# A change to a kernel

A Trainium2 kernel in Tile. Each change is traced through the code before it is run; then its result is given, and at the end why.

## The inputs

From the reference program:

~~~python
D_MODEL = 1024
BATCH = 1
SEQ = 512
DEPTH = 1
GRID_W = 64
D_MIX = D_MODEL
EPS = 1e-6
CONV_W = 256
CONV_K = 3
NA_HEADS = 4
NA_DH = 64
NA_W = NA_HEADS * NA_DH
NA_KH = 8
NA_KW = 16
GDN_HEADS = 4
GDN_DK = 128
GDN_DV = 128
GDN_W = GDN_HEADS * GDN_DV
GDN_CONV_K = 3
GDN_CHUNK = 64
GDN_QKV = 2 * GDN_HEADS * GDN_DK + GDN_W
IN_SPLITS = (CONV_W, CONV_W, CONV_W, NA_W, NA_W, NA_W, GDN_QKV, GDN_W, 2 * GDN_HEADS, 2 * GDN_HEADS)
D_IN = 3 * CONV_W + 3 * NA_W + GDN_QKV + GDN_W + 4 * GDN_HEADS
N_GROUPS = 4
EXPERTS_PER_GROUP = 8
N_EXPERTS = N_GROUPS * EXPERTS_PER_GROUP
TOP_K = 2
D_EXPERT = 512
MOE_BLOCK = 256
CHUNK = 64
HEAD_DIM = 64
N_HEADS_FOX = 8
N_HEADS_CHUNK = 8
WIDTH_FOX = N_HEADS_FOX * HEAD_DIM
WIDTH_CHUNK = N_HEADS_CHUNK * HEAD_DIM
LEFT_CHUNKS = 8
BAND_CHUNKS = LEFT_CHUNKS + 1
REL_CLIP = 128
Q_BLOCK = 128
D_FF = 2816
CONV_WIDTH = 3
LN_EPS = 1e-5
N_MOD = 6
PROJ_COLS = sum(PROJ_SIZES)
_drawn_inputs = setup_inputs
def setup_inputs(seed=0):
    out = dict(first_inputs(seed))
    for name, value in second_inputs(seed + 1).items():
        if name != "x":
            out[name + "_2"] = value
    return out
def setup_inputs(seed=0):
    import zlib
    import numpy as np
    out = dict(_drawn_inputs(seed))
    spreads = {}
    factors = {'norm_mix_w': 4.857,
     'norm_ffn_w': 15.078,
     'na_rpb': 50.373,
     'gdn_a_log': 2.99,
     'gdn_norm_w': 41.841,
     'router_group_b': 64.0,
     'router_expert_b': 64.0,
     'rel_bias_2': 5.837,
     'conv_b_2': 8.0,
     'b_ada_2': 6.537,
     'ln1_b_2': 5.416,
     'ln2_b_2': 5.681}
    for name, (base, spread) in spreads.items():
        noise = np.random.default_rng([zlib.crc32(name.encode()), seed]).standard_normal(out[name].shape)
        drawn = base * np.exp(spread * noise) if base else spread * noise
        out[name] = __import__('jax').numpy.asarray(drawn.astype(out[name].dtype))
    for name, factor in factors.items():
        out[name] = (out[name] * factor).astype(out[name].dtype)
    return out
~~~

## The kernel

This version passes the check below. Parts that the changes do not touch are left out, as marked.

~~~python
import math
from contextlib import ExitStack, contextmanager
import concourse.bass as bass
import concourse.tile as tile
from concourse import bass_utils, mybir
from concourse._compat import with_exitstack
F32 = mybir.dt.float32
F32R = mybir.dt.float32r
BF16 = mybir.dt.bfloat16
I32 = mybir.dt.int32
AF = mybir.ActivationFunctionType
OP = mybir.AluOpType
AX = mybir.AxisListType
P = 128
T = 512
D = 1024
KT = D // P
NTT = T // P
NEG = -1.0e30
CAP = 64
NE = 32
NS, NS2, NS3 = 3, 5, 2
XLAG = 2
NPRE = 4
NOV = 2
NSG = NE - NPRE - NOV
NB = NSG + 2 * NOV
# ... lines 28 to 34 stand in the diff
          3: [(1, 0, 1, 0), (1, 1, 1, 1), (1, 1, 1, 1)],
          1: [(1, 1, 0, 4)]}
SEQ1 = ("S0 B0 S1 M0 B1 R0 S2 M1 C0 s s B2 R1 S3 M2 C1 s s B3 R2 " + "a " * 9 + "M3 C2 R3 C3 s s s s " + "A b " * 9 + "B d " * 9 +
        "w " + "D " * 9)
W2A = (8, 9, 10)
SHARE = 3
WB = 4
LEAD = 12.0
LA = 4
AE = (0, 0, 1, 1)
QB, PTB, NCB = 12, 4, 4
NR = T // CAP - 1
# ... lines 47 to 56 left out
def order_tiles(spec):
    c, out = {}, []
    for ch in spec:
        i = c[ch] = c.get(ch, -1) + 1
        out.append(("g", "kqv".index(ch), i) if ch in "kqv" else ("c", i // 3, i % 3) if ch == "c" else (ch, i, 0))
# ... lines 62 to 65 left out
for _name, _w in (("c", 8), ("c2", 8), ("nmix", 8), ("nffn", 8), ("bada", 48), ("bada2", 48), ("conva", 6),
# ... lines 67 to 79 left out
class Plan:
    def __init__(self):
        self.st, self.now, self.at = [], 0.0, {}
    def add(self, prio, gen, after=0.0):
        self.st.append([prio, len(self.st), self.now + after, gen, ()])
        self.st.sort(key=lambda s: s[:2])
    def done(self, name, after=0.0):
        self.at[name] = self.now + after
    def run(self):
        while self.st:
            best, soon = None, 1e9
            for s in self.st:
                if any(n not in self.at for n in s[4]):
                    continue
                r = max([s[2]] + [self.at[n] for n in s[4]])
# ... lines 95 to 98 left out
            if best is None:
# ... lines 100 to 102 left out
            c = next(best[3], None)
            if c is None:
                self.st.remove(best)
            elif isinstance(c[0], str):
# ... lines 107 to 110 left out
def run_all(*gens):
    for g in gens:
        for _ in g:
            pass
@with_exitstack
def kernel_body(ctx: ExitStack, tc: tile.TileContext, a: dict, out, dbg=None, stop=99):
    nc = tc.nc
    PSUM = bass.MemoryType.PSUM
    def open_pool(name, stack=None, **kw):
        s = ExitStack() if stack is None else stack
# ... lines 121 to 127 left out
    def nm(s):
        uid[0] += 1
        return f"{s}_{uid[0]}"
    def bank():
        return ps.tile([P, 512], F32, tag="b", name=nm("b"))
    def wtile(src, pool=None, tag="ws"):
        kw = {"xs": {"bufs": 2}, "kg": {"bufs": 1}, "we": {"bufs": NE4}}.get(tag, {})
        t = (pool or stream).tile([P, 2048], F32, tag=tag, name=nm(tag), **kw)
        n = 1
        for x in src.shape[1:]:
            n *= x
        v = t[:, :n]
        if len(src.shape) == 4:
            v = v.rearrange("p (a b c) -> p a b c", a=src.shape[1], b=src.shape[2])
        elif len(src.shape) == 3:
            v = v.rearrange("p (a b) -> p a b", a=src.shape[1])
        nc.sync.dma_start(v, src)
        return v
    def mm(o, l, r, start, stop):
        nc.tensor.matmul(o, l, r, start=start, stop=stop)
    def stt(o, i0, s, i1, op0, op1, **kw):
        return nc.vector.scalar_tensor_tensor(o, i0, s, i1, op0=op0, op1=op1, **kw)
    def tt(o, i0, i1, op, eng=None):
        (eng or nc.vector).tensor_tensor(o, i0, i1, op)
    def ts_(o, i0, s1, s2, op0, op1=None, eng=None):
        if op1 is None:
            (eng or nc.vector).tensor_scalar(o, i0, s1, None, op0=op0)
        else:
            (eng or nc.vector).tensor_scalar(o, i0, s1, s2, op0=op0, op1=op1)
    def f32v(x):
        return x.bitcast(F32)
    ENG = (mybir.EngineType.PE, mybir.EngineType.DVE, mybir.EngineType.Activation)
    def order(i, before):
        tc.add_manual_dep(i, before.name, mybir.DependencyInfo(mybir.DependencyClass.NoSync, mybir.DependencyReason.DATA),
                          reason="order of issue")
    @contextmanager
    def in_order(chain=True, ENG=ENG):
        traced = nc.cur_bb.bb.instructions
        last = traced[-1]
        yield
        n = next(k for k in reversed(range(len(traced))) if traced[k] is last) + 1
        prev = {}
        for i in reversed(traced[:n]):
            if i.engine in ENG and i.engine not in prev:
                prev[i.engine] = i
                if len(prev) == len(ENG):
                    break
        for i in traced[n:]:
            if i.engine in ENG:
                if i.engine in prev:
                    order(i, prev[i.engine])
                if chain:
                    prev[i.engine] = i
    def dump(name, ap):
        if dbg is not None:
            dbg(name, ap)
    NT8 = range(KT)
# ... lines 185 to 193 left out
    def col(n, i=None, w=1):
        s, e = _COLS[n]
        return cols[:, s:e] if i is None else cols[:, s + i:s + i + w]
# ... lines 197 to 204 left out
    def row_dram(colv, n, pool, scale=1.0):
        tp = bank()
        nc.tensor.transpose(tp[0:n, 0:colv.shape[0]], colv, ident)
# ... lines 208 to 212 left out
    class QSum:
        def __init__(self, n):
            self.o, self.i, self.n = bank(), 0, n
# ... lines 216 to 230 left out
    class RunSum:
        def __init__(self, pool, n):
            self.acc = pool.tile([P, T], F32, name=nm("acc"))
            self.prev, self.i, self.n = None, 0, n
        def add(self, t):
            self.i += 1
            if self.i == self.n:
                self.last = t
            elif self.i == 2:
                tt(self.acc, self.prev, t, OP.add, nc.gpsimd)
            elif self.i > 2:
                tt(self.acc, self.acc, t, OP.add, nc.gpsimd)
            self.prev = t
        def cols(self):
            return tok_cols([self.acc, self.last])
    def square(pool, t):
        s_ = pool.tile([P, T], F32, tag="sq", name=nm("sq"), bufs=3)
        nc.scalar.activation(s_, t, AF.Square)
        return s_
    def rsqrt(o, i, scale, eps):
        ts_(o, i, scale, eps, OP.mult, OP.add)
        nc.scalar.activation(o, o, AF.Sqrt)
        nc.vector.reciprocal(o, o)
    def rsqrt_n(o, i, scale, eps):
        x = small.tile(list(o.shape), F32, tag="nrx", name=nm("nrx"))
        t = small.tile(list(o.shape), F32, tag="nrt", name=nm("nrt"))
        ts_(x, i, scale, eps, OP.mult, OP.add)
        ts_(o.bitcast(I32), x.bitcast(I32), -0.5, float(0x5f3759df), OP.mult, OP.add)
        for _ in range(3):
# ... lines 260 to 262 left out
    def split(hi, lo, src, leng=None):
        nc.scalar.copy(hi, src)
        tt(lo, src, f32v(hi), OP.subtract, leng)
    class Act:
        def __init__(self, pool, n, tag, bufs):
            self.hi, self.lo = [], []
            for _ in range(n):
                self.hi.append(pool.tile([P, T], F32R, tag=tag, name=nm(tag), bufs=bufs))
                self.lo.append(pool.tile([P, T], F32R, tag=tag, name=nm(tag), bufs=bufs))
    def wsplit(pool, src, shape, bufs, leng=None):
        wh = pool.tile([P] + list(shape), F32R, tag="wh", name=nm("wh"), bufs=bufs)
        wl = pool.tile([P] + list(shape), F32R, tag="wl", name=nm("wl"), bufs=bufs)
        split(wh, wl, src, leng)
# ... lines 276 to 290 left out
    def proj_N(o, act, wh, wl, k, n):
        for j in range(NTT):
            s = slice(j * P, (j + 1) * P)
# ... lines 294 to 296 left out
    def log1p_exp_neg_abs(o, y, pool, tag):
        sh = list(y.shape)
# ... lines 299 to 301 left out
        ts_(t2, t1, 2.0, None, OP.add)
# ... lines 303 to 305 left out
        ts_(t3, t2, 1.0 / 17, 1.0 / 15, OP.mult, OP.add)
        for n in (13, 11, 9, 7, 5, 3, 1):
            tt(t3, t3, t2, OP.mult)
            ts_(t3, t3, 1.0 / n, None, OP.add)
# ... lines 310 to 312 left out
    def c2(name, shape=(P, T), dt=F32):
        return CN.tile(list(shape), dt, tag="t2", name=nm(name), bufs=8)
    def c4(name, shape, dt=F32R):
        return c4p[1].tile(list(shape), dt, tag="w4", name=nm(name), bufs=2 * NW)
    def csplit(src, shape, leng=None):
        wh, wl = c4("wh", shape), c4("wl", shape)
        split(wh, wl, src, leng)
# ... lines 320 to 334 left out
    def ada(pool, wname, mod, b, w=None):
        w = wtile(a[wname][b]) if w is None else w
# ... lines 337 to 358 left out
    class Heap:
        @staticmethod
        def tile(shape, dt, tag=None, name=None, bufs=None):
            return ht(tag or name, dt)
# ... lines 363 to 373 left out
    def begin_front():
# ... lines 375 to 380 left out
        def ada_dma(b):
            ada_w[b] = wtile(a["wada"][b])
# ... lines 383 to 394 left out
        def slab_split(i):
            for m in range(2):
                w0[m, i] = [ht("w0", F32R).rearrange("p (k f) -> p k f", k=4) for _ in range(2)]
# ... lines 398 to 408 left out
        for k in NT8:
# ... lines 410 to 437 left out
        for j in NT8:
# ... lines 439 to 473 left out
            ada_next.append((wn_, md, b, wtile(a[wn_][b]) if wn_ != "c2" else None))
# ... lines 475 to 477 left out
        for _ in range(n):
# ... lines 479 to 494 left out
    def nat_out():
# ... lines 496 to 504 left out
        for jp in range(2):
            nv = ht("nv").rearrange("p (j f) -> p j f", j=2)
            for i in range(2):
                src = nvd[:, 16 * (2 * jp + i):16 * (2 * jp + i) + 16, :].rearrange("r c f -> c r f")
# ... lines 509 to 535 left out
        nc.scalar.activation(o, src, AF.Copy, scale=taps[1])
# ... lines 537 to 597 left out
    def na_units():
# ... lines 599 to 601 left out
        def finish(x):
# ... lines 603 to 611 left out
            for t in range(t0, t1 + 1):
                d_, s_ = PT[t][:, (i - first[t]) * P:(i - first[t] + 1) * P], tp[:, (t - t0) * P:(t - t0 + 1) * P]
# ... lines 614 to 635 left out
        for h in range(4):
# ... lines 637 to 639 left out
            PT = [ht("PT") for _ in range(4)]
            for i in range(4):
# ... lines 642 to 652 left out
                pend.append((h, i, t0, t1, sp, den, PT))
# ... lines 654 to 665 left out
    hs = [{} for _ in range(4)]
# ... lines 667 to 679 left out
    def prep(h):
        C = hs[h]
# ... lines 682 to 692 left out
        gm = [ht4("gm") for _ in range(2)]
# ... lines 694 to 696 left out
        for d, r in ((0, "LE"), (1, "LT")):
# ... lines 698 to 702 left out
            dd.append(dec)
# ... lines 704 to 707 left out
        dd.append(ht4("dec"))
# ... lines 709 to 721 left out
        for r in range(15, 0, -1):
# ... lines 723 to 725 left out
            tt(X[:, 0:r, r:16], X[:, 0:r, r:16], v, OP.subtract, nc.gpsimd)
# ... lines 727 to 729 left out
        for j, x in enumerate((X, XT)):
            i_ = nc.sync.dma_start(blocks16(xd[h % 2][j]), x)
            order(i_.ins, st["dma"])
# ... lines 733 to 743 left out
    def levels(h):
        C = hs[h]
        for n in ("L16", "L32", "L64"):
            bt = []
            for d in range(2):
# ... lines 749 to 753 left out
                bt.append(BT)
                yield 0.94, L_A * d
            for d in range(2):
# ... lines 757 to 761 left out
                tt(x, x, o.rearrange("p (c j) -> p c j", c=4), OP.subtract)
# ... lines 763 to 771 left out
        C["Y"] = [C["X"][0], C["XT"][1]]
        del C["G"], C["X"], C["XT"]
        plan.done("L%d" % h)
    def scan(h):
        C = hs[h]
        Y = C["Y"]
# ... lines 778 to 781 left out
        for step in range(4):
            W = []
            for d in range(2):
# ... lines 785 to 796 left out
                W.append((d, c, q_, rhs))
            yield 0.46, L_S
            V = []
            for d, c, q_, rhs in W:
                mm(q_[1], Y[d][:, c], rhs, True, True)
# ... lines 802 to 806 left out
                V.append(vw)
            yield 0.46, L_S
            for (d, c, q_, _), vw in zip(W, V):
                Sn = None
                if step < 3:
                    kd = F1.tile([P, P], F32, tag="kd", name=nm("kd"), bufs=2)
                    ts_(kd, kn[h][:, c], ekd[:, d, c, h:h + 1], 0.0, OP.mult, OP.add, nc.gpsimd)
# ... lines 814 to 842 left out
    def norm(h):
# ... lines 844 to 849 left out
        yg[h] = c2("yg")
        stt(yg[h], tp, col("gnorm"), zs[h], OP.mult, OP.mult)
        yield 0.94, 0.0
    def chain(*gs):
        for g_ in gs:
            yield from g_
# ... lines 856 to 864 left out
    def kqv(kind, h, o):
# ... lines 866 to 869 left out
        if nat is not None:
# ... lines 871 to 873 left out
    def dense():
        nat_out()
        for m, (t, x, y) in enumerate(TILES):
# ... lines 877 to 898 left out
            if m == len(TILES) - 2:
                st["wo"] = wtile(a["w_outT"][0])
# ... lines 901 to 904 left out
            elif t == "c":
                post_conv(x, y, o)
            elif t == "z":
# ... lines 908 to 910 left out
            elif t == "g":
# ... lines 912 to 916 left out
    def na_all():
        yield from need("m%d" % ORD.rindex("n"))
        yield 0.0, 2.0
        for _ in na_units():
            yield 1.5, L_NA
    with in_order(False, (mybir.EngineType.SP,)):
# ... lines 923 to 926 left out
        plan.run()
# ... lines 928 to 933 left out
    moe = ExitStack()
    stream2 = moe.enter_context(tc.tile_pool(name="stream2", bufs=NS2, reuse_waits="tile"))
    moe, M = open_pool("moe", moe)
# ... lines 937 to 940 left out
    class C2:
        @staticmethod
        def tile(shape, dt, tag=None, name=None, bufs=None):
            return c2(tag or name, shape, dt)
    K = M.tile([P, 2, NTT], F32, name="K")
    ud = dpool.tile([T, D], F32, name="ud")
    yd = dpool.tile([2 * T, D], F32, name="yd")
    rt = M.tile([P, NTT, 2, 9], BF16, name="rt")
    tokr = M.tile([P, T], F32, name="tokr")
    nc.sync.dma_start(tokr, a["tokr"].broadcast_to([P, T]))
    nc.scalar.copy(rt[:, :, :, 0:3], col("rt").rearrange("p (j i n) -> p j i n", j=NTT, i=2))
    olist = M.tile([P, P], F32, name="olist")
    oint = M.tile([P, 2, P], I32, name="oint")
    G2 = M.tile([P, D], F32, name="G2")
    pat = M.tile([P, 256], F32, name="pat")
    nc.sync.dma_start(pat, a["pat"].broadcast_to([P, 256]))
# ... lines 957 to 961 left out
    codes = M0.tile([P, NR + 2, NE], F32, name="codes")
    nc.sync.dma_start(codes.rearrange("p r e -> p (r e)"), a["codes"].broadcast_to([P, (NR + 2) * NE]))
    xt = [M.tile([P, 4, T], F32, tag="xs", name=nm("xt"), bufs=2) for _ in range(2)]
    for k in range(0, KT, 2):
        nc.sync.dma_start(xt[k // 4][:, k % 4:k % 4 + 2], a["xT"][:, k:k + 2])
    xt = [xt[k // 4][:, k % 4] for k in NT8]
# ... lines 968 to 975 left out
    def x1_turn(m):
# ... lines 977 to 979 left out
        for jp in range(2):
            src = tp[:, jp * 256:jp * 256 + 256].rearrange("p (j f) -> p j f", j=2)
            d_ = xb[:, 2 * jp:2 * jp + 2, m * P:(m + 1) * P]
            if jp or m >= KT - XLAG:
                nc.scalar.copy(d_, src)
            else:
                nc.vector.tensor_copy(d_, src)
    def rows_out(m0_, m1_):
        nc.sync.dma_start(ud.rearrange("(j p) f -> p j f", p=P)[:, :, m0_ * P:m1_ * P], xb[:, :, m0_ * P:m1_ * P])
    for m in range(KT + XLAG):
        if m < KT:
            if m % 2 == 0:
                w = st["wo"] if m == 0 else wtile(a["w_outT"][m // 2])
# ... lines 993 to 996 left out
        if m == 0:
            with in_order(False):
# ... lines 999 to 1002 left out
                for k in NT8:
# ... lines 1004 to 1026 left out
    def parts(n, x):
        r_ = small.tile([P, NTT, 2], F32, tag="prt", name=nm("prt"))
        for i in range(3):
            nc.gpsimd.tensor_copy(rt[:, :, :, n + i], r_ if i else x)
            if i < 2:
                tt(r_, r_ if i else x, rt[:, :, :, n + i], OP.subtract, nc.gpsimd)
    pls = c2("pls")
# ... lines 1034 to 1043 left out
    parts(3, rs[:, :, None].to_broadcast([P, NTT, 2]))
    dump("lg", lg)
    def s3(n, w=1, pool=M0):
        return pool.tile([P, NTT, w], F32, name=nm(n))
    def bcl(x, w):
        return x.to_broadcast([P, NTT, w])
    def first_max(vals, w, mx, oh):
        nc.vector.tensor_reduce(mx[:, :, 0], vals, axis=AX.X, op=OP.max)
        t = s3("fm", w)
        idx = s3("ix")
        io = row("iota")[:, None, :w].to_broadcast([P, NTT, w])
        tt(t, vals, bcl(mx, w), OP.is_lt)
        stt(t, t, 1000.0, io, OP.mult, OP.add)
# ... lines 1057 to 1063 stand in the diff
    ts_(pen, og, 1.0, -NEG, OP.subtract, OP.mult)
    tt(el.rearrange("p j (q e) -> p (j q) e", q=4), lg[:, :, 4:36].rearrange("p j (q e) -> p j q e", q=4),
       pen.rearrange("p j q -> p (j q)")[:, :, None].to_broadcast([P, NTT * 4, 8]), OP.add)
    m1, m2 = s3("m1"), s3("m2")
    A1, A2 = s3("A1", 32), s3("A2", 32)
    first_max(el, 32, m1, A1)
    stt(el, A1, 3.0 * NEG, el, OP.mult, OP.add)
    first_max(el, 32, m2, A2)
    Ab = M0.tile([P, NTT, 32], BF16, name="Ab")
    tt(Ab, A1, A2, OP.add)
    ltb = M0.tile([P, P], BF16, name="ltb")
# ... lines 1075 to 1084 left out
    key = s3("key", 32)
    tt(key, pr_[:, :128].rearrange("p (j e) -> p j e", j=NTT),
       row("e512")[:, None, :].to_broadcast([P, NTT, 32]), OP.add)
    for i, A in enumerate((A1, A2)):
        t = s3("kt", 32)
        tt(t, key, A, OP.mult)
        nc.vector.tensor_reduce(K[:, i, :], t, axis=AX.X, op=OP.add)
    def group(p0):
        sl = c2("slots", (P, 256))
        tt(sl.rearrange("p (b s) -> p b s", b=4), olist[:, p0:p0 + 4][:, :, None].to_broadcast([P, 4, CAP]),
           pat[:, None, 0:CAP].to_broadcast([P, 4, CAP]), OP.add)
        return make_xs(sl, 1 if p0 == NSG + 2 else 2)
    ya.close()
    c4p[0].close()
    ex_, EX = open_pool("ex", side="right")
    xg = [EX.tile([P, D], F32, name="xg%d" % h) for h in range(2)]
# ... lines 1101 to 1118 stand in the diff
                ts_(oh_[i][:, j, :w], slots[:, :w], K[:, i, j:j + 1], None, OP.is_equal)
        yield
        b = bank()[:, :2 * n].rearrange("p (h n) -> p h n", h=2)
        for h in range(nh):
            for j in range(NTT):
                for i in range(2):
                    mm(b[:, h], oh_[i][:, j, h * P:(h + 1) * P], rt[:, j, i, :n], j == 0 and i == 0, j == NTT - 1 and i == 1)
        sc = small.tile([P, 3, 2], F32, tag="sc", name=nm("sc"))
        e = small.tile([P, 2], F32, tag="se", name=nm("se"), bufs=2)
        gi = small.tile([P, 2], I32, tag="gi", name=nm("gi"), bufs=2)
        ri = M.tile([P, 2], I32, tag="ri", name=nm("ri"), bufs=3)
        dg = M.tile([P, 2, P], F32, tag="dg", name=nm("dg"), bufs=1)
        nc.vector.tensor_reduce(sc[:, 0, :nh], b[:, :nh, 0:2], axis=AX.X, op=OP.add)
        ts_(e[:, :nh], sc[:, 0, :nh], 0.0, 4096.0, OP.is_equal, OP.mult)
        stt(gi[:, :nh], sc[:, 0, :nh], -1.0, e[:, :nh], OP.add, OP.add)
        for h in range(nh):
            nc.gpsimd.indirect_dma_start(out=xg[h][:np_], out_offset=None, in_=ud[:, :],
                                         in_offset=bass.IndirectOffsetOnAxis(ap=gi[:np_, h:h + 1], axis=0),
                                         bounds_check=T - 1, oob_is_err=False)
        nc.vector.tensor_reduce(sc[:, 1, :nh], b[:, :nh, 3:6], axis=AX.X, op=OP.add)
        for h in range(nh):
            ts_(dg[:, h], ident, sc[:, 1, h:h + 1], None, OP.mult)
        tt(e[:, :nh], e[:, :nh], b[:, :nh, 2], OP.add)
        last[0] = stt(ri[:, :nh], sc[:, 0, :nh], -1.0, e[:, :nh], OP.add, OP.add)
        if n > 6:
# ... lines 1144 to 1156 stand in the diff
    seq, nis = list(WSEQ), [0]
    ahead, st3 = [], [None]
    def issue(src, skip=""):
        nis[0] += 1
        skip += "e" if nis[0] > 6 * NE - NLATE else ""
        i = next(i for i, c in enumerate(seq) if c not in skip)
        c = seq.pop(i)
        if c != "x":
            seq.append(c)
        pool, tag = {"s": (stream, "ws"), "t": (stream2, "ws2"), "u": (st3[0], "ws3"), "x": (M, "xs"), "k": (M, "kg"),
                     "e": (EX, "we")}[c]
        return wtile(src, pool, tag)
    def wexp(src):
        return ahead.pop(0) if ahead else issue(src)
# ... lines 1171 to 1174 left out
        return [w[0][q], w[1][q]] if q < 2 else list(w[2])
    def order_w(us_):
        for i, u in enumerate(us_):
            for q in range(2):
                yield from wreq(u, q)
            if i:
                yield from wreq(us_[i - 1], 2)
        yield from wreq(us_[-1], 2)
    def static(e):
        return lambda: [[a[n][e, q] for q in range(2)] for n in ("ew1", "ew3", "ew2")]
# ... lines 1185 to 1210 stand in the diff
        b = [bank(), bank()]
        for kh in range(2):
            w1, w3 = [wexp(x) for x in wreq(u, kh)]
            for i in range(4):
                k = 4 * kh + i
                mm(b[0][r[0], :], xs[:, k, sl], w1[:, i, :], k == 0, k == KT - 1)
                mm(b[1][r[1], :], xs[:, k, sl], w3[:, i, :], k == 0, k == KT - 1)
            if kh == 0:
                yield
        s_, g_ = c2("sil", (n, 512)), c2("ge", (n, 512))
        nc.scalar.activation(s_, b[0][r[0], :], AF.Silu)
        tt(g_, s_, b[1][r[1], :], OP.mult)
        yield
        tp = bank()
        for k in range(4):
            nc.tensor.transpose(tp[:, k * n:(k + 1) * n], g_[:, k * P:(k + 1) * P], ident[0:n, 0:n])
        gT = c2("gT", (P, 4 * n)).rearrange("p (k s) -> p k s", k=4)
        nc.scalar.copy(gT.rearrange("p k s -> p (k s)"), tp[:, :4 * n])
        yield
        b = [bank(), bank()]
        w2s = wreq(u, 2)
        for kh in range(2):
            w2 = wexp(w2s[kh])
            for i in range(2):
                k = 2 * kh + i
                for q in range(2):
                    mm(b[q][r[q], :], gT[:, k, :], w2[:, i, q * 512:(q + 1) * 512], k == 0, k == 3)
        yield [b[q][r[q], :] for q in range(2)]
    def slot_side(sc):
        S = c2("S", dt=F32R)
        ts_(S, tokr, sc[:, 0:1], None, OP.is_equal)
        return S, sc[:, 2:3]
    def out_tile():
        return EX.tile([P, D], F32, tag="y", name=nm("y"), bufs=3)
    def evac(b, Y, r):
        for q in range(2):
            f_ = slice(q * 512, (q + 1) * 512)
            tt(Y[r, f_], b[q], G2[r, f_], OP.mult)
    def evac_y(b, Yh, Yl, gsl, r, leng):
        for q in range(2):
            y, f_ = c2("y")[r], slice(q * 512, (q + 1) * 512)
            stt(y, b[q], gsl[r], G2[r, f_], OP.mult, OP.mult)
            split(Yh[r, f_], Yl[r, f_], y, leng)
    def scatter(Yh, Yl, S, js=range(NTT)):
        for j in js:
            for q in range(2):
                f_ = slice(q * 512, (q + 1) * 512)
# ... lines 1258 to 1262 left out
    def dyn(i):
        ev = nc.values_load(oint[0:1, 0, i:i + 1] if isinstance(i, int) else oint[0:1, 0, bass.ds(i, 1)], min_val=0,
                            max_val=NE - 1, engines=(mybir.EngineType.SP,))
# ... lines 1266 to 1268 left out
    def results(u, b):
        ps_, r = u["pair"], u["rows"]
        if u["last"]:
            if "Y" not in ps_:
                ps_["S"], ps_["Y"] = slot_side(made[ps_["grp"]][2]["sc"][:, :, ps_["h"]]), \
                    [EX.tile([P, D], F32R, tag="y", name=nm("Yp"), bufs=3) for _ in range(2)]
            evac_y(b, *ps_["Y"], ps_["S"][1], r, nc.gpsimd if u["last"] < ONEHOT else None)
            if r.stop == P:
                late.append((*ps_["Y"], ps_["S"][0]))
            return
        if "Y" not in ps_:
            ps_["Y"] = out_tile()
        evac(b, ps_["Y"], r)
        if r.stop == P:
            send(ps_["Y"], made[ps_["grp"]][2]["ri"], ps_["h"])
    def run(us_):
        prev = None
        def end(p):
            next(p[1])
            nc.scalar.activation(small.tile([P, 1], F32, tag="warm", name=nm("warm")), ones[:, 0:1], AF.Sqrt)
            results(p[0], next(p[1]))
        for u in us_:
            h = u.get("hook", lambda i: None)
            h(0)
            x = expert(u["xs"](), u["sl"], u)
            next(x)
            h(1)
            if prev:
                next(prev[1])
            h(2)
            next(x)
            h(3)
            if prev:
                results(prev[0], next(prev[1]))
# ... lines 1303 to 1306 left out
    def listing():
        with tc.issue_after(last[0].ins):
            cntf = M0.tile([P, NE], F32, name="cntf")
            nc.vector.tensor_copy(cntf, pr_[:, 128:160])
            ones_r = M0.tile([P, NR * NE], F32, name="ones_r")
            nc.vector.memset(ones_r, 1.0)
            where = M0.tile([P, NR + 2, NE], F32, name="where")
            fl = M0.tile([P, NR, NE], F32, name="fl")
            for r in range(NR):
                ts_(fl[:, r, :], cntf, float(CAP * (r + 1)), None, OP.is_gt)
            two, one, nt, no = [M0.tile([P, NE], F32, name="l%d" % i) for i in range(4)]
            nc.vector.tensor_copy(two, fl[:, 0, :])
            nc.vector.memset(two[:, :NPRE], 0.0)
            nc.vector.tensor_tensor_scan(nt, ones_r[:, :NE], two, 0.0, OP.mult, OP.add)
            stt(two, nt, NOV + 0.5, two, OP.is_lt, OP.mult)
            ts_(one, two, -1.0, 1.0, OP.mult, OP.add)
            nc.vector.memset(one[:, :NPRE], 0.0)
            nc.vector.tensor_tensor_scan(no, ones_r[:, :NE], one, 0.0, OP.mult, OP.add)
            ts_(nt, nt, -2.0, float(NSG + 2 * NOV + 1), OP.mult, OP.add)
            tt(nt, nt, two, OP.mult)
            ex1 = M0.tile([P, NE], F32, name="ex1")
            ts_(ex1, no, -float(NSG + 1), 0.0, OP.add, OP.max)
            tt(no, no, ex1, OP.add)
            tt(no, no, one, OP.mult)
            tt(where[:, 0, :], no, nt, OP.add)
            ts_(ex1, where[:, 0, :], float(NSG), None, OP.is_gt)
            stt(where[:, 1, :], where[:, 0, :], 1.0, ex1, OP.add, OP.mult)
            tt(fl[:, 0, :], fl[:, 0, :], two, OP.subtract)
            flf = fl.rearrange("p r e -> p (r e)")
            run = M0.tile([P, NR * NE], F32, name="run")
            nc.vector.tensor_tensor_scan(run, ones_r, flf, 0.0, OP.mult, OP.add)
            stt(where[:, 2:, :].rearrange("p r e -> p (r e)"), run, float(NB), flf, OP.add, OP.mult)
# ... lines 1339 to 1356 stand in the diff
            with tc.For_i(NB, nov, 1) as it:
                u = {"w": dyn(it)}
                kb = small.tile([P, 1], F32, tag="gsl", name=nm("kb"))
                nc.vector.tensor_copy(kb, olist[:, bass.ds(it, 1)])
# ... lines 1361 to 1372 stand in the diff
        g_ = []
        for p in range(p0, min(p0 + 4, NB)):
            if p < NSG:
                g_.append({"w": lambda p=p: dyn(p), "n": CAP})
            elif (p - NSG) % 2 == 0:
                g_.append({"w": lambda p=p: dyn(p), "n": P})
# ... lines 1379 to 1385 stand in the diff
                if k not in made:
                    made[k] = group(seq_g[k - 1])
                for _ in range(PLAN_F[len(groups[g_]) if g_ else 0][i][q]):
                    next(made[k][1], None)
        return steps
    for n, g_ in enumerate(groups):
        at = 0
        pairs = [{"grp": n, "h": h} for h in range(2)]
        for i, u in enumerate(g_):
            u["xs"] = lambda n=n: made[n][0]
            u["sl"] = slice(at, at + u["n"])
            u["rows"] = slice(at % P, at % P + u["n"])
            u["pair"] = pairs[at // P]
            u["hook"] = hook(n, i)
            at += u["n"]
    flat_us = [u for g_ in groups for u in g_]
    for i, u in enumerate(flat_us):
        u["last"] = max(0, (i - (len(flat_us) - 2 * ONEHOT)) // 2 + 1)
    def zero_rows():
        z = out_tile()
        nc.gpsimd.memset(z, 0.0)
        for u in flat_us[-2 * ONEHOT::2]:
            send(z, made[u["pair"]["grp"]][2]["ri"], u["pair"]["h"])
    def come_back():
        ts = []
        for j in range(NTT):
            t = EX.tile([P, 2048], F32, tag="we", name=nm("yb"), bufs=NE4).rearrange("p (i f) -> p i f", i=2)
            nc.gpsimd.dma_start(t, yd.rearrange("(i j p) f -> j p i f", i=2, j=NTT)[j])
            ts.append(t)
        yield
        for j in range(NTT):
            for i in range(2):
                stt(xb[:, j], ts[j][:, i], gt[:, i, j:j + 1], xb[:, j], OP.mult, OP.add)
            yield
    back = come_back()
    def last_hook(i, h):
        def steps(q):
            h(q)
            if i == 2 and q > 2 or i == 3 and q < 3:
                next(back)
            if i % 2:
                if not q:
                    st["S"] = scatter(*late.pop())
                next(st["S"])
        return steps
    for i in range(4):
        flat_us[i - 4]["hook"] = last_hook(i, flat_us[i - 4]["hook"])
# ... lines 1433 to 1442 stand in the diff
    def drow(pool, n):
        t = pool.tile([P, D], F32, name=nm(n))
        nc.sync.dma_start(t, a[n].broadcast_to([P, D]))
        return t
    def mrow(pool, c, n):
        t = pool.tile([P, D], F32, name=nm(n))
        for i in range(2):
            nc.scalar.copy(t[:, i * 512:(i + 1) * 512], bc_rows(c[:, 4 * i:4 * i + 4]))
        return t
    def sc1(n, bufs=4):
# ... lines 1453 to 1456 left out
    def turned(act, us, A, B, pool, j0=0, share=9):
        n = len(us) * P
        w_ = slice(j0 * P, j0 * P + n)
        for k in NT8:
# ... lines 1461 to 1465 left out
            ts_(t, tp, A[:, k:k + 1], B[:, k:k + 1], OP.mult, OP.add)
            tt(act.lo[k][:, w_], t, f32v(act.hi[k][:, w_]), OP.subtract, None if k % share == share - 1 else nc.gpsimd)
            yield
    ts_(mods2[:, 8:16], mods2[:, 8:16], 1.0, None, OP.add)
    ALPHA = 2.0 ** 0.25
    if stop <= 4:
        run_all(scatter(*late.pop()))
# ... lines 1473 to 1489 left out
    def moments(j):
        nmu, v, ir2 = sc1("nmu"), sc1("var"), sc1("ir2")
        ts_(nmu, sums[j], 0.0, -1.0 / D, OP.add, OP.mult)
        sqsum(C2, v, us[j], nmu)
        q_ = rx[:, j:j + 1]
        ts_(q_, q_, 1.0 / D, 1e-6, OP.mult, OP.add)
        ts_(ir2, q_, 1e-5, None, OP.mult)
        sums[j] = nmu, v, ir2
    def root(j):
        nmu, v, ir2 = sums[j]
        ts_(v, v, 1.0 / D, ir2, OP.mult, OP.add)
        nc.scalar.activation(v, v, AF.Sqrt)
    def scaled(j):
        nmu, v, _ = sums[j]
        nc.vector.reciprocal(v, v)
        if j % 2:
            ts_(us[j], us[j], nmu, v, OP.add, OP.mult)
# ... lines 1507 to 1509 left out
    NG = 8
    wcnt, w2ahead = [0], {}
    def w2_split(i):
        if i % 2 == 0:
            st["w2"] = wtile(a["w_in2T"][i // 2])
# ... lines 1515 to 1520 left out
    v1p = [[bank() for _ in range(2)] for _ in range(2)]
    def v1_split(hf, w, leng):
        for kp in range(4):
# ... lines 1524 to 1526 left out
            v1w.append((wh, wl))
            yield
    def v1_mm(js):
        for hf in range(2):
            for k in NT8:
                wh, wl = [x[:, k % 2] for x in v1w[4 * hf + k // 2]]
                for j in js:
                    t = slice(j * P, (j + 1) * P)
# ... lines 1535 to 1540 left out
    with in_order():
        wv = [wtile(a["w_v2"][1, hf]) for hf in range(2)]
        s_ = chain(v1_split(0, wv[0], nc.gpsimd), v1_split(1, wv[1], None))
# ... lines 1544 to 1552 left out
        def get(c):
            if c not in tr_:
                if c in "ABD":
                    tr_[c] = v1_mm({"A": [0], "B": [1], "D": [2, 3]}[c])
                else:
                    j0, j1 = {"a": (0, 1), "b": (1, 2), "d": (2, 4)}[c]
                    tr_[c] = turned(hB, us[j0:j1], mods2[:, 8:16], mods2[:, 0:8], BX, j0)
            return tr_[c]
        for c in SEQ1.split():
            if len(c) == 2:
                {"S": lambda t: run_all(scatter(*last2, [t])), "B": begin, "M": moments, "R": root, "C": scaled}[c[0]](int(c[1]))
            elif c == "s":
                next(s_, None)
            elif c == "w":
                for i in W2A:
                    w2ahead[i] = w2_split(i)
            else:
                next(get(c), None)
        assert all(next(g_, 0) == 0 for g_ in tr_.values())
# ... lines 1572 to 1579 left out
    gates = [None] * 16
# ... lines 1581 to 1584 left out
    ts_(dmask, cmg[:, 1], 1.0, -NEG, OP.subtract, OP.mult)
    qkv = {br: {"q": [None] * 4, "k": [None] * 4} for br in range(2)}
    def proj_v(br):
        vN = qkv[br]["v"] = [B2.tile([P, 512], F32, tag="gate", name=nm("vN"), bufs=NG) if br else
                             BA.tile([P, 512], F32, name=nm("vN")) for _ in range(NTT)]
# ... lines 1590 to 1594 left out
        for hf in range(2):
            wv = wtile(a["w_v2"][br, hf])
            pv = [bank(), bank()]
            o = [pv[j // 2][:, (j % 2) * 256:(j % 2) * 256 + 256] for j in range(NTT)]
            for kp in range(2):
                wh, wl = wsplit(B2, wv[:, 4 * kp:4 * kp + 4, :], (4, 256), WB, nc.gpsimd if kp else None)
                for i in range(4):
                    k = 4 * kp + i
                    for j in range(NTT):
                        t = slice(j * P, (j + 1) * P)
# ... lines 1605 to 1610 left out
    def proj_qk(br, j):
        def t(n):
            return BA.tile([P, T], F32R, tag="qk", name=nm(n), bufs=QB)
        r = [slice(0, 64), slice(64, P)]
        o = tile_T(8 * br + 2 * j)
        qkv[br]["q"][j] = q = [t("q") for _ in range(2)]
        for i in range(2):
            nc.scalar.activation(q[i][r[i]], o[r[i]], AF.Copy, scale=0.125)
            stt(q[i][r[1 - i]], o[r[i]], 0.125, f32v(q[i][r[i]]), OP.mult, OP.subtract)
        yield 5.2
        o = tile_T(8 * br + 2 * j + 1)
        kh, kl = [t("kh") for _ in range(2)], [t("kl") for _ in range(2)]
        qkv[br]["k"][j] = kh, kl
        for i in range(2):
            nc.scalar.copy(kh[i][r[i]], o[r[i]])
            nc.scalar.copy(kh[i][r[1 - i]], o[r[i]])
            for h_ in r:
                tt(kl[i][h_], o[r[i]], f32v(kh[i][r[i]]), OP.subtract)
        yield 5.2
    def gate_tile(n, pool):
        o = tile_T(16 + n)
        gates[n] = pool.tile([P, T], F32, tag="gate", name=nm("gate"), bufs=NG if pool is B2 else 16 - NG)
        nc.scalar.activation(gates[n], o, AF.Tanh, scale=0.5)
        yield 5.2
    def forget_gates():
# ... lines 1636 to 1641 left out
        for k in NT8:
# ... lines 1643 to 1655 left out
        stt(lf, fy, 0.0, lf, OP.min, OP.subtract)
# ... lines 1657 to 1668 left out
    def attention():
        pend = []
        def finish(x):
# ... lines 1672 to 1676 left out
            else:
                ts_(sp[:, :w_], sp[:, :w_], den, None, OP.mult, eng=nc.gpsimd)
# ... lines 1679 to 1687 left out
            if i == 3 and hh == 1:
                v = qkv[br]["v"]
                for k in range(4):
                    for g_ in range(2):
                        h = 2 * hp + g_
                        nc.tensor.matmul(po[64 * g_:64 * g_ + 64, k * P:], v[k][:, 64 * h:64 * h + 64],
                                         PT[g_][:, PO[k]:PO[k] + T - k * P], start=k == 0, stop=k == 3,
                                         skip_group_check=True)
                nc.scalar.copy(oF[:, 4 * br + hp, :], po)
        for br in (1, 0):
            q = qkv[br]
            for hp in range(4):
                nb, PT = [], []
                for hh in range(2):
# ... lines 1702 to 1708 left out
                    nb.append(n_)
                    PT.append(BA.tile([P, 1280], F32, tag="PT", name=nm("PT"), bufs=PTB))
                po = None
                for i in range(NTT):
                    for hh in range(2):
# ... lines 1714 to 1731 left out
                        pend.append((br, hp, hh, i, sp, den, PT, po))
# ... lines 1733 to 1741 left out
    def weave(main, n, side, cost, lead):
        done = 0.0
        for i, _ in enumerate(main):
            while done < lead + (cost - lead) * (i + 1) / n:
                c_ = next(side, None)
                if c_ is None:
# ... lines 1748 to 1751 left out
        run_all(side)
    qk11 = proj_qk(1, 1)
    with in_order():
        run_all(proj_v(1), proj_qk(1, 0))
        next(qk11)
# ... lines 1757 to 1762 left out
    ts_(mods2[:, 32:48], mods2[:, 32:48], 1.0, None, OP.add)
    ts_(mods2[:, 16:24], mods2[:, 16:24], 1.0, 0.5, OP.add, OP.mult)
# ... lines 1765 to 1772 left out
    run_all(*[gate_tile(n, BC) for n in range(NG, 16)])
    mg = Act(B2, KT, "hB", 16)
    for m in NT8:
        if m % 4 == 0:
            w = [wtile(a["w_br"][br, m // 4]) for br in range(2)]
        for br in range(2):
# ... lines 1779 to 1785 left out
            stt(gates[n], gates[n], 1.0, o, OP.add, OP.mult)
        tt(gates[2 * m], gates[2 * m], gates[2 * m + 1], OP.add, nc.gpsimd)
        split(mg.hi[m], mg.lo[m], gates[2 * m])
# ... lines 1789 to 1794 left out
    for j in range(NTT):
        ts_(xb[:, j], xb[:, j], rx[:, j:j + 1], ALPHA, OP.mult, OP.mult)
        tt(xb[:, j], xb[:, j], arow, OP.mult, nc.gpsimd if j % 2 else None)
    def mm_tok(o, act, k, j, wh, wl, first, last_):
        s_ = slice(j * P, (j + 1) * P)
        mm(o, act.hi[k][:, s_], wh, first, False)
        mm(o, act.lo[k][:, s_], wh, False, False)
        mm(o, act.hi[k][:, s_], wl, False, last_)
    def gated(pool, o, row_, y, accum=None, scale=1.0):
        t = pool.tile([P, 512], F32, tag="gt", name=nm("gt"), bufs=2)
        tt(t, o, row_, OP.mult)
        if accum is None:
# ... lines 1807 to 1809 left out
    halves = [slice(0, 512), slice(512, D)]
    def row_scaled(w, row_):
        tt(w, w, row_[:, None].to_broadcast(list(w.shape)), OP.mult, nc.gpsimd)
    s1 = W2.tile([P, NTT, 2], F32, name="s1")
    us, st1, st2 = [None] * NTT, [None] * NTT, [None] * NTT
    def spread(pool, y, s_):
        nmu, v = sc1("nmu"), sc1("var")
        ts_(nmu, s_[0], s_[1] if len(s_) > 1 else 0.0, -1.0 / D, OP.add, OP.mult)
        sqsum(pool, v, y, nmu)
        return nmu, v
    def root_(v):
        ts_(v, v, 1.0 / D, 1e-5, OP.mult, OP.add)
# ... lines 1822 to 1845 left out
    def up_first(f, val, wu):
        w = []
        for i in range(2):
            wh, wl = [B2.tile([P, 4, P], F32R, tag="gate", name=nm("up"), bufs=NG) for _ in range(2)]
            split(wh, wl, wu[:, val, 4 * i:4 * i + 4], nc.gpsimd if val else None)
            w.append((wh, wl))
# ... lines 1852 to 1855 left out
    def up_half(w, o, pair):
        s_ = slice(256 * pair, 256 * pair + 256)
# ... lines 1858 to 1993 left out
def layout(i):
# ... lines 1995 to 2066 left out
    gates = np.stack([t[6], t[7]], axis=1).reshape(16, P, KT, P)
# ... lines 2068 to 2102 left out
~~~

## The check

Each version is built for the chip and then run in the instruction-level simulator with its race detector on. The run must end, and the outputs must be finite and agree with the reference within bounds. A version can fail by a data race, a semaphore race, a deadlock, NaN or inf, wrong values, a read of memory that it has not written, or a refusal by the build. The simulator fills memory that was never written with NaN and refuses most reads of bytes that still belong to an earlier tile. Tile gives a tile its slot at its first write; tiles of one tag take their slots in the order in which the code first writes them, while other ready work may be reordered; a deadlock over slots is found when the kernel is built.

## Change 1, to the kernel above

~~~diff
--- before.py
+++ after.py
@@ -28,7 +28,7 @@
 seq_g = [0, 4, NSG - 2, 8, NSG + 2, 12, 16, 20]
 NE4 = 4
 NLATE = 38
-WSEQ = "tttttkssseeee"
+WSEQ = "tttttkssseeeex"
 ONEHOT = 3
 PLAN_F = {0: [(0, 0, 0, 0), (0, 0, 0, 0), (1, 0, 1, 0), (2, 2, 2, 2)],
           4: [(1, 0, 1, 0), (0, 0, 0, 0), (1, 1, 1, 1), (1, 1, 1, 1)],
@@ -1057,7 +1057,7 @@
         nc.vector.tensor_reduce(idx[:, :, 0], t, axis=AX.X, op=OP.min)
         tt(oh, io, bcl(idx, w), OP.is_equal)
     gl = lg[:, :, 0:4]
-    gmx, og, eg4, pg = s3("gmx"), s3("og", 4), s3("eg4", 4), s3("pg")
+    gmx, og = s3("gmx"), s3("og", 4)
     first_max(gl, 4, gmx, og)
     el = s3("el", 32)
     pen = s3("pen", 4)
@@ -1101,18 +1101,18 @@
     for h in range(2):
         nc.gpsimd.memset(xg[h], 0.0)
     oh_ = [EX.tile([P, NTT, 256], BF16, name="oh%d" % i) for i in range(2)]
-    def evac_x(o, b, m):
+    def evac_x(o, b, eng, m):
         A, B = ab[:, 8 + m:9 + m], mods[:, 24 + m:25 + m]
-        if m % 2:
+        if eng % 2:
             nc.scalar.activation(o, b, AF.Identity, scale=A, bias=B)
         else:
             ts_(o, b, A, B, OP.mult, OP.add)
-    def make_xs(slots, nh=2, n=9, np_=P):
+    def make_xs(slots, nh=2, n=9, apart=False):
         xs = M.tile([P, KT, 256], F32, tag="xs", name=nm("xs"), bufs=2)
         ix = {}
-        return xs, fill_xs(slots, xs, nh, n, np_, ix), ix
+        return xs, fill_xs(slots, [xs[:, m] for m in NT8], nh, n, P, ix, apart), ix
     last = [None]
-    def fill_xs(slots, xs, nh, n, np_, ix):
+    def fill_xs(slots, xs, nh, n, np_, ix, apart=False):
         w = nh * P
         for j in range(NTT):
             for i in range(2):
@@ -1144,13 +1144,14 @@
             nc.vector.tensor_reduce(sc[:, 2, :nh], b[:, :nh, 6:9], axis=AX.X, op=OP.add)
         ix["ri"], ix["sc"] = ri, sc
         yield
-        for m in NT8:
-            b = bank()[:, :256]
-            w = (nh - 1) * P + np_
-            for h in range(nh):
-                mm(b[:, h * P:h * P + np_], xg[h][:np_, m * P:(m + 1) * P], dg[:np_, h, :np_], True, True)
-            evac_x(xs[:, m, :w], b[:, :w], m)
-            yield
+        for hs_ in ([[h] for h in range(nh)] if apart else [range(nh)]):
+            for m in NT8:
+                b = bank()[:, :256]
+                w = slice(hs_[0] * P, hs_[-1] * P + np_)
+                for h in hs_:
+                    mm(b[:, h * P:h * P + np_], xg[h][:np_, m * P:(m + 1) * P], dg[:np_, h, :np_], True, True)
+                evac_x(xs[m][:, w], b[:, w], 1 if apart and not hs_[0] else m, m)
+                yield
     def send(Y, ri, h, np_=P):
         nc.gpsimd.indirect_dma_start(out=yd[:, :], out_offset=bass.IndirectOffsetOnAxis(ap=ri[:np_, h:h + 1], axis=0),
                                      in_=Y[:np_], in_offset=None, bounds_check=2 * T - 1, oob_is_err=False)
@@ -1185,26 +1186,23 @@
     wq = order_w([{"w": static(e)} for e in range(NPRE)])
     for _ in WSEQ:
         ahead.append(issue(next(wq)))
-    xl = M.tile([P, KT, 256], F32, tag="xs", name="xl", bufs=2)
-    made = {0: make_xs(pat, n=6)}
+    made = {0: make_xs(pat, n=6, apart=True)}
     next(made[0][1])
     next(made[0][1])
-    with tc.issue_after(last[0].ins):
-        tt(eg4, gl, bcl(gmx, 4), OP.subtract)
+    eg4, pg, ex, dn = s3("eg4", 4, M), s3("pg", 1, M), s3("ex", 1, M), s3("dn", 1, M)
+    gt = M.tile([P, 2, NTT], F32, name="gt")
+    def gates():
         nc.scalar.activation(eg4, eg4, AF.Exp)
         nc.vector.tensor_reduce(pg[:, :, 0], eg4, axis=AX.X, op=OP.add)
         nc.vector.reciprocal(pg, pg)
-        gt = M.tile([P, 2, NTT], F32, name="gt")
-        ex = s3("ex")
-        tt(ex, m2, m1, OP.subtract)
         nc.scalar.activation(ex, ex, AF.Exp)
-        dn = s3("dn")
         ts_(dn, ex, 1.0, None, OP.add)
         nc.vector.reciprocal(dn, dn)
         tt(gt[:, 0, :], pg[:, :, 0], dn[:, :, 0], OP.mult)
         tt(gt[:, 1, :], gt[:, 0, :], ex[:, :, 0], OP.mult)
         dump("K", K)
         dump("gt", gt)
+        parts(6, gt.rearrange("p i j -> p j i"))
     def expert(xs, sl, u, wexp=wexp):
         n = sl.stop - sl.start
         r = [slice(0, n), slice(P - n, P)]
@@ -1339,18 +1337,41 @@
             entc = M0.tile([P, 1], F32, name="entc")
             wf_ = where.rearrange("p r e -> p (r e)")
             stt(wf_, wf_, col("pos1"), codes.rearrange("p r e -> p (r e)"), OP.is_equal, OP.mult, accum_out=entc)
+            tt(eg4, gl, bcl(gmx, 4), OP.subtract)
+            tt(ex, m2, m1, OP.subtract)
+            ts_(oint[:, 1, 0:1], run[:, NR * NE - 1:NR * NE], float(NB), None, OP.add)
+        with in_order():
+            for _ in NT8:
+                next(made[0][1])
             nc.vector.tensor_copy(olist, bc_rows(entc, 1)[:, :P])
             oef = M0.tile([P, P], F32, name="oef")
             ts_(oef, olist, 1.0 / 512, -0.5 + 1.0 / 1024, OP.mult, OP.add)
             nc.vector.tensor_copy(oint[:, 0, :], oef)
-            ts_(oint[:, 1, 0:1], run[:, NR * NE - 1:NR * NE], float(NB), None, OP.add)
             dump("olist", olist)
             dump("oint", oint[:, 0, :])
     def rows_():
         listing()
         m0.close()
         st3[0] = moe.enter_context(tc.tile_pool(name="stream3", bufs=NS3, reuse_waits="tile"))
-        parts(6, gt.rearrange("p i j -> p j i"))
+        seq[:0] = "u" * NS3
+        for _ in range(NS3):
+            ahead.append(issue(next(wq)))
+    class Parts:
+        def __init__(self, get):
+            self.get, self.at = get, (None, None)
+        def __getitem__(self, i):
+            return self.get(self, *i)
+    def loop_w(src):
+        n = 1024 // src.shape[2]
+        def get(s_, _, i, f):
+            if s_.at[0] != i // n:
+                t = out_tile()
+                nc.sync.dma_start(t.rearrange("p (i f) -> p i f", i=n), src[:, i // n * n:i // n * n + n])
+                s_.at = i // n, t
+            f = f.indices(src.shape[2])
+            o = i % n * src.shape[2]
+            return s_.at[1][:, o + f[0]:o + f[1]]
+        return Parts(get)
     def beyond():
         if a.get("_over", True):
             nov = nc.values_load(oint[0:1, 1, 0:1], min_val=NB, max_val=NB + 2 * T // CAP - 1)
@@ -1361,12 +1382,14 @@
                 sl = c2("sl", (P, 256))
                 ts_(sl, pat, kb, None, OP.add)
                 ix = {}
-                run_all(fill_xs(sl, xl, 1, 9, CAP, ix))
-                x = expert(xl, slice(0, CAP), u, lambda src: wtile(src, st3[0], "ws3"))
+                xl = [c2("xl").rearrange("p (m s) -> p m s", m=2) for _ in range(KT // 2)]
+                run_all(fill_xs(sl, [xl[m // 2][:, m % 2] for m in NT8], 1, 6, CAP, ix))
+                x = expert(Parts(lambda s_, _, k, r: xl[k // 2][:, k % 2, r]), slice(0, CAP), u, loop_w)
                 for _ in range(3):
                     next(x)
+                b = next(x)
                 Y = out_tile()
-                evac(next(x), Y, slice(0, CAP))
+                evac(b, Y, slice(0, CAP))
                 send(Y, ix["ri"], 0, CAP)
     groups = [[{"w": static(e), "n": CAP} for e in range(NPRE)]]
     for p0 in seq_g:
@@ -1379,7 +1402,10 @@
         groups.append(g_)
     def hook(g_, i):
         def steps(q):
-            if i == 0 and q == 1:
+            if g_ == 0 and i == 0:
+                for _ in range(2):
+                    next(made[0][1])
+            elif i == 0 and q == 1:
                 run_all(made[g_][1])
             k = g_ + 1
             if k < len(groups):
@@ -1433,10 +1459,8 @@
     flat_us[-8]["after"] = zero_rows
     flat_us[-7]["after"] = lambda: next(back)
     rows_()
-    run_all(made[0][1])
     beyond()
-    seq[:0] = "x" + "u" * NS3
-    M.tile([P, KT, 256], F32, tag="xs", name="xl2", bufs=2)
+    gates()
     with in_order():
         run(flat_us)
     run_all(back)
~~~

### Trace

1. The hunks, in order.
 - `WSEQ` gains "x": a 14th prefetched weight, tag "xs" in M.
 - `eg4`, `pg` leave M0 for M; `ex`, `dn`, `gt` are also made in M.
 - `evac_x` takes `eng` apart from `m`. `fill_xs` takes a list of column APs and a flag `apart`, which runs eight m steps per half h.
 - `xl` leaves tag "xs"; `made[0]` is apart, n=6.
 - Gate arithmetic becomes `gates()`, called after `beyond()`; its two subtractions go to the end of `listing`.
 - `listing` gets an `in_order` block with eight steps of `made[0]`. `rows_` issues the two "u" weights.
 - `Parts` and `loop_w` feed the overflow loop from "y" tiles; `xl` becomes four "t2" tiles.
 - `hook` takes two `made[0]` steps per q at group 0, unit 0. `run_all(made[0][1])` before `beyond()` and `xl2` are gone.

2. Does the 14-weight prefetch match consumption? `order_w` gives u0 q0,q1 (4), u1 q0,q1 (4), u0's w2 (2), u2 q0,q1 (4): the 14th is u2's second w3. `rows_` adds two, 16 of 24. `run` takes kh0 of u, the transposes of prev, kh1 of u, then w2 of prev: the same order. `ahead.pop(0)` therefore returns the right source.

3. Tag "xs", two slots, first writes: xt0, xt1, weight x, `made[0]`'s xs, `made[1]`'s xs. `PLAN_F[0]` gives `made[1]` one step at i=2 q=0 and one at i=2 q=2, then two per q at i=3. Its first xs write is its third step, at i=3 q=0, after u2's kh1 has read weight x. The slot is free by then.

4. Is `made[0]` fully stepped? Its yields are 1 (one-hot) + 1 (gather) + 8 + 8 = 18. Steps taken: two `next`, eight in `listing`, then 2×4 in unit 0's hooks = 18. No StopIteration. Units 0 and 1 read columns 0:64 and 64:128, the h=0 half written in `listing`; unit 2 reads 128:192, written in unit 0's hooks. That order is right.

5. Evacuation shapes: for `[[0],[1]]`, `w` is slice(0,128) then slice(128,256), and the matmul writes exactly `b[:, h*P:h*P + np_]`. In the loop, nh=1, np_=64 gives slice(0,64), all written. For `range(2)`, the slice is 0:256. `b` is PSUM, read by ScalarE or VectorE, which is legal. No unwritten column is read.

6. Gate tiles: `gl`, `gmx`, `m1`, `m2` sit in M0 and are last read at the end of `listing`, before `m0.close()`. `eg4` and `ex` are written there, and `gates()` reads only M tiles. `rt` columns 6:9 are filled by `parts(6, ...)` in `gates()`. The loop now uses n=6, group 0 uses n=6, and the n=9 groups come after `gates()`. The later `gates = [None] * 16` rebinds the name only after the call. Closed.

7. Overflow loop weights: w1 `[P,4,512]` gives n=2, so i=0 loads w1 and w3 tiles, and i=2 loads two more. Tag "y" has three slots; the fourth tile takes the slot of the first w1 tile, whose last matmul is i=1. For w2, n=1 and offset 0. `out_tile()` for Y now comes after `b = next(x)`, when the weight tiles have no readers left. Tag "t2" in one trip: sl, four xl, sil, ge, gT = 8 against bufs=8; sl ends with the one-hots. No cycle there.

8. What does `made[0]` still hold when the loop begins? Its second step makes `dg = M.tile([P, 2, P], F32, tag="dg", ..., bufs=1)` and writes both halves with `ts_(dg[:, h], ident, ...)`. The eight steps in `listing` read `dg[:np_, 0, :np_]` only. The reads of `dg[:np_, 1, :np_]` are the last eight steps, in unit 0's hooks inside `run(flat_us)`.

9. Between the two stands `beyond()`. Its body calls `run_all(fill_xs(sl, [...], 1, 6, CAP, ix))`, which makes a new "dg" tile and writes `dg[:, 0]`. With bufs=1 that write needs the one slot released. The release depends on all accessors of the first dg, including the eight matmuls traced after the loop. Those matmuls follow the `For_i` block in the program, so the loop's write waits for instructions that lie behind the loop.

10. Could anything break that cycle? The earlier `run_all(made[0][1])` in front of `beyond()` let the dg go, and it is removed. Reordering cannot lift the matmuls over the loop: each writes a new bank of tag "b", the loop's body first writes banks of that tag too, and tiles of one tag take their slots in the order in which the code first writes them. The guard `a.get("_over", True)` defaults to building the loop; whether a caller sets it false is in omitted lines. A run-time trip count of zero does not help, because slots are assigned while building. The printed lines leave the cycle open.

11. Neighbouring tiles of the same call. `xg[0]` and `xg[1]` are fixed tiles; the loop with nh=1 rewrites only `xg[0]`, and `made[0]`'s pending half needs `xg[1]`, so its values survive. `ri` has three slots: `made[0]`'s, and the loop's, fit. `sc`, `e` and `gi` of `made[0]` have had their last reads in its second step, except `sc` kept in ix, unused for group 0. `oh_` is dependency-tracked and already consumed.

12. Weighing: weight order, step count, tag "xs", columns, gate tiles and loop tags hold. The single-slot "dg" is live across a block that requests a second "dg". That is certain on every schedule once the loop is built, and it is met at slot assignment, before any value is computed. The forecast is a deadlock over slots found by the build.

Verdict before the run: it deadlocks (chance of passing: 8 in 100).

### Result

The version deadlocked.

~~~text
DeadlockException: Deadlock detected!
Tile ws2_1044_4503 (needed by I-4504, InstDMACopy from kernel.py::144) is waiting for a slot of tag 'ws2' of pool 'stream2' (bufs=5); all of that tag's slots are held by ws2_925_3972, ws2_926_3974, ws2_927_3976, ws2_928_3978, ws2_929_3980.
Tile kg_1061_4570 (needed by I-4571, InstDMACopy from kernel.py::144) is waiting for a slot of tag 'kg' of pool 'moe' (bufs=1); all of that tag's slots are held by kg_930_3982.
Tile dg_972_4195 (needed by I-4144, BassTileLoopBlock from kernel.py::1378) is waiting for a slot of tag 'dg' of pool 'moe' (bufs=1); all of that tag's slots are held by dg_945_4030.
If the tiles on a line above must be live at the same time, raise bufs= for their tag or give some of them another tag.
  line 2122, in kernel: with _tile.TileContext(nc) as tc:
~~~

## Trying a fix

Step 9 found it: the loop block I-4144 wants dg_972, while dg_945, the tile of `made[0]`, holds the only slot of `dg` (bufs=1). The ws2 and kg waits likely follow. The loop needs another slot; tag "y" is idle there and costs no space.

~~~diff
--- before.py
+++ after.py
@@ -1128,5 +1128,8 @@
         gi = small.tile([P, 2], I32, tag="gi", name=nm("gi"), bufs=2)
         ri = M.tile([P, 2], I32, tag="ri", name=nm("ri"), bufs=3)
-        dg = M.tile([P, 2, P], F32, tag="dg", name=nm("dg"), bufs=1)
+        if np_ < P:
+            dg = out_tile()[:, :2 * P].rearrange("p (h n) -> p h n", h=2)
+        else:
+            dg = M.tile([P, 2, P], F32, tag="dg", name=nm("dg"), bufs=1)
         nc.vector.tensor_reduce(sc[:, 0, :nh], b[:, :nh, 0:2], axis=AX.X, op=OP.add)
         ts_(e[:, :nh], sc[:, 0, :nh], 0.0, 4096.0, OP.is_equal, OP.mult)
~~~

Only the loop passes `np_=CAP`, so its diagonal leaves tag "dg", and the pending half of `made[0]` keeps its slot. In the loop the "y" tile is last read by the eight matmuls of `fill_xs`, before the weight tiles need its slot again, and no printed "y" tile is live across the loop. No pool grows. The remaining risk is a second fault behind the deadlock, in the loop's new weight tiles or in left-out lines. Chance of passing: 77 in 100.

The patched version passed the check.

The run confirms that the deadlock is gone, and with it the ws2 and kg waits, whose tags the patch leaves alone; the version was not run on a chip. The patch cures the fault for the check and keeps the split halves. It gives up some room for load-ahead: the loop's diagonal takes one of the three "y" slots, so a trip's third weight tile waits for that diagonal's matmuls. That "y" is idle is read from printed lines only. `bufs=2` on "dg" would take 1 KiB more per partition, which the pools open during `run(flat_us)` do not leave of the about 208 KiB; that was not run.

## Why change 1 failed

A tile's slot is released only after its last reader, and a reader that has to stay behind a runtime loop block, as the order of tag "b" makes these matmuls do, cannot release a slot that the block itself needs. The change moved eight of the matmuls that read the first "dg" tile behind the block, and with `bufs=1` no other slot was left for the loop's tile. Before the change, `run_all(made[0][1])` in front of `beyond()` ended every read of the first "dg" tile before the loop, so one slot was enough.

On a chip. The build stops while the instructions are being ordered, so no program exists and nothing reaches a chip.

The trace in hindsight. The forecast of a deadlock was right, and steps 8 and 9 decided it. Step 10 left open whether the caller builds the loop; the message names a `BassTileLoopBlock`, so it is built. The patched version keeps the split halves, the `loop_w` tiles on "y" and the moved gate tiles. Step 6's clause that `gates()` reads only M tiles leaves out `r_`, a tile of `small` that `parts` writes and reads there; the deadlock does not turn on it. Step 7's count of "y" tiles shifts by one in it: the diagonal comes first, and the fourth tile, w1's second, takes the diagonal's slot.

To carry over. When instructions are moved past a runtime loop block, list every tile from before the block that they still read or write, and check that the loop body asks for no tile of the same tag unless `bufs` leaves as many free slots as the body uses.
